# A change to a kernel

A Trainium2 kernel in Tile for eight cores. Each change is traced through the code before it is run; then its result is given, and at the end why.

## The inputs

From the reference program:

~~~python
D_MODEL = 1024
BATCH = 1
SEQ = 2048
DEPTH = 1
MIX_WIDTH = D_MODEL
ATT_WIDTH = MIX_WIDTH // 2
CONV_WIDTH = MIX_WIDTH - ATT_WIDTH
ATT_HEADS = 4
ATT_DH = ATT_WIDTH // (2 * ATT_HEADS)
ATT_VH = 2 * ATT_DH
CONV_GROUPS = 8
CONV_K = 3
D_FF = ((8 * D_MODEL // 3 + 255) // 256) * 256
N_BUCKETS = 32
MAX_DISTANCE = 128
Q_BLOCK = 128
EPS = 1e-6
IN_WIDTH = 3 * ATT_WIDTH + 3 * CONV_WIDTH
kernel_name = 'hybrid_diffattn_shortconv_encoder'
_drawn_inputs = setup_float32
def setup_float32(seed: int = 0) -> dict:
    key = jax.random.key(0)
    ks = jax.random.split(key, 20)
    f32 = jnp.float32
    nrm = lambda k, shape, scale: jax.random.normal(k, shape, f32) * scale
    return {
        'x': jax.random.normal(ks[0], (BATCH, SEQ, D_MODEL), f32),
        'norm_mix_g': 1.0 + nrm(ks[1], (DEPTH, D_MODEL), 0.02),
        'w_in': nrm(ks[2], (DEPTH, D_MODEL, IN_WIDTH), D_MODEL ** -0.5),
        'lambda_q1': nrm(ks[3], (DEPTH, ATT_DH), 0.1),
        'lambda_k1': nrm(ks[4], (DEPTH, ATT_DH), 0.1),
        'lambda_q2': nrm(ks[5], (DEPTH, ATT_DH), 0.1),
        'lambda_k2': nrm(ks[6], (DEPTH, ATT_DH), 0.1),
        'subln_g': 1.0 + nrm(ks[7], (DEPTH, ATT_VH), 0.02),
        'rel_bias': nrm(ks[8], (N_BUCKETS, ATT_HEADS), 0.5),
        'conv_w': nrm(ks[9], (DEPTH, CONV_K, CONV_WIDTH), CONV_K ** -0.5),
        'w_out': nrm(ks[10], (DEPTH, MIX_WIDTH, D_MODEL), MIX_WIDTH ** -0.5),
        'norm_ffn_g': 1.0 + nrm(ks[11], (DEPTH, D_MODEL), 0.02),
        'w_gate': nrm(ks[12], (DEPTH, D_MODEL, D_FF), D_MODEL ** -0.5),
        'w_up': nrm(ks[13], (DEPTH, D_MODEL, D_FF), D_MODEL ** -0.5),
        'w_down': nrm(ks[14], (DEPTH, D_FF, D_MODEL), D_FF ** -0.5),
        'final_g': 1.0 + nrm(ks[15], (D_MODEL,), 0.02),
    }
def setup_float32(seed=0):
    import zlib
    import numpy as np
    out = dict(_drawn_inputs(seed))
    spreads = {}
    factors = {'lambda_q1': 4.691,
     'lambda_k1': 3.414,
     'lambda_q2': 8.0,
     'subln_g': 5.848,
     'norm_ffn_g': 4.87,
     'final_g': 2.859}
    for name, (base, spread) in spreads.items():
        noise = np.random.default_rng([zlib.crc32(name.encode()), seed]).standard_normal(out[name].shape)
        drawn = base * np.exp(spread * noise) if base else spread * noise
        out[name] = __import__('jax').numpy.asarray(drawn.astype(out[name].dtype))
    for name, factor in factors.items():
        out[name] = (out[name] * factor).astype(out[name].dtype)
    return out
def setup_inputs():
    return {k: jnp.asarray(v).astype(jnp.bfloat16) for k, v in setup_float32(0).items()}
~~~

## The kernel

This version passes the check below. Parts that the changes do not touch are left out, as marked.

~~~python
import math
from contextlib import ExitStack
import numpy as np
import ml_dtypes
import concourse.bass as bass
import concourse.tile as tile
from concourse import mybir
from concourse.bass_isa import ReduceOp
from concourse.libnrt import PhysicalAddress, get_dma_mask_from_physical, logical_to_physical_core_id
F32 = mybir.dt.float32
BF = mybir.dt.bfloat16
ACT = mybir.ActivationFunctionType
OP = mybir.AluOpType
AX = mybir.AxisListType
ET = mybir.EngineType
D, S, R = 1024, 2048, 256
H, NF, DFF = 4, 22, 2816
EPS = 1e-6
VP = 130
VO, QO, NO, CW = R, R + 2 * VP, 2 * R + 2 * VP, 2 * R + 2 * VP + 4
SAFE = 56.0
EVERY = [list(range(8))]
def input_shard_spec():
    return {}
def _bucket(rel):
    n_half, max_exact = 16, 8
    ret = np.where(rel > 0, n_half, 0).astype(np.int32)
    n = np.abs(rel).astype(np.int32)
    nf = np.maximum(n, 1).astype(np.float32)
    large = max_exact + (
        np.log(nf / np.float32(max_exact)) / np.float32(math.log(128 / max_exact)) * np.float32(n_half - max_exact)
    ).astype(np.int32)
    large = np.minimum(large, n_half - 1)
    return ret + np.where(n < max_exact, n, large)
# ... lines 35 to 49 left out
def kernel(tc, ins, outs):
    nc = tc.nc
    out = outs[0][:]
    ins = {k: v[:] for k, v in ins.items()}
# ... lines 54 to 56 left out
    ident_d = nc.inline_tensor(np.eye(128, dtype=np.float32).astype(ml_dtypes.bfloat16), name="ident")
    scratch = nc.dram_tensor("bias_rows", [128, 512], BF)
# ... lines 59 to 63 left out
    base = (pid // 4) * 4
    with ExitStack() as st:
        cp = st.enter_context(tc.sbuf_pool(name="const", bufs=1))
        wp = st.enter_context(tc.sbuf_pool(name="wts", bufs=10))
        ps = st.enter_context(tc.psum_pool(name="ps", bufs=3))
# ... lines 69 to 72 left out
        x_sb = cp.tile([128, 2, D], BF, name="x_sb")
        xh = wk.tile([2, D], BF, name="xh", tag="oz")
        core = cp.tile([128, 32], F32, name="core")
        ident = cp.tile([128, 128], BF, name="ident")
        vec = ap.tile([32, 128], BF, name="vec")
        relb = cp.tile([32, 1], BF, name="relb")
        far = cp.tile([128, 2], BF, name="far")
        onehot = ap.tile([32, 512], BF, name="onehot")
        relrow = cp.tile([1, 32], BF, name="relrow")
        lam_v = ap.tile([128, 4, 64], BF, name="lam_v")
        fg = cp.tile([128, D], BF, name="fg")
        for rt in range(2):
# ... lines 85 to 87 left out
        def load_w(src):
            t = wp.tile([128, 8, 512], BF, name="w", tag="w")
            nc.sync.dma_start(out=t[:, :, : src.shape[-1]], in_=src)
            return t
# ... lines 92 to 102 left out
        def big():
            return ps.tile([128, 2, 512], F32, name="s", tag="s")
        def bank(i):
            return ps.tile([128, 512], F32, name=f"acc{i}", tag=f"acc{i}", bufs=1)
        warm = wk.tile([128, 512], BF, name="warm", tag="sg")
        nc.vector.memset(warm[:], 0.0)
        def busy(n):
            wps = bank(1)
            for _ in range(n):
                nc.tensor.matmul(wps[:], warm[:, 0:128], warm[:], start=True, stop=True)
# ... lines 113 to 120 left out
        mhalf = cp.tile([128, 2], F32, name="mhalf")
        nc.gpsimd.memset(mhalf[:], -0.5)
        ones = cp.tile([128, 1], BF, name="ones")
        nc.gpsimd.memset(ones[:], 1.0)
        euler = cp.tile([128, 1], F32, name="euler")
        nc.gpsimd.memset(euler[:], math.e)
        def rstd_of(dst, a, b, p=128):
            m = wk.tile([128, 1], F32, name="m", tag="m", bufs=4)
            nc.vector.scalar_tensor_tensor(out=m[:p, :], in0=a, scalar=EPS, in1=b, op0=OP.add, op1=OP.add)
            return nc.gpsimd.tensor_tensor(out=dst, in0=m[:p, :], in1=mhalf[:p, 0:1], op=OP.pow)
        def sq_act(src, acc_out, n=D):
            s_ = wk.tile([128, 512], BF, name="sqa", tag="sqa")
            nc.scalar.activation(s_[: src.shape[0], : src.shape[1]], src, ACT.Square, scale=n**-0.5, accum_out=acc_out)
        def sq_dve(src, acc_out, n=D):
            s_ = wk.tile([128, 512], BF, name="sqd", tag="sqd")
            nc.vector.scalar_tensor_tensor(
                out=s_[: src.shape[0], : src.shape[1]], in0=src, scalar=1.0 / n, in1=src, op0=OP.mult, op1=OP.mult,
                accum_out=acc_out,
            )
        ss = cp.tile([128, 3, 2], F32, name="ss")
        rstd = cp.tile([128, 4], F32, name="rstd")
        u = wk.tile([128, 2, D], BF, name="u", tag="P")
        uh = wk.tile([2, D], BF, name="uh", tag="oz")
        uT = ap.tile([128, 8, R + 2], BF, name="uT")
        gm = cp.tile([128, 32], F32, name="gm")
        def norm_sums(rt):
            sq_act(x_sb[:, rt, 0:512], ss[:, rt, 0:1])
            sq_dve(x_sb[:, rt, 512:1024], ss[:, rt, 1:2])
            rstd_of(rstd[:, rt : rt + 1], ss[:, rt, 0:1], ss[:, rt, 1:2])
        def norm_T(rt):
            nc.vector.tensor_scalar_mul(u[:, rt, :], x_sb[:, rt, :], rstd[:, rt : rt + 1])
            tp = ps.tile([128, 8, 128], BF, name="tp", tag="s")
            for t in range(8):
                nc.tensor.transpose(tp[:, t, :], u[:, rt, t * 128 : (t + 1) * 128], ident[:])
            return tp
        def norm_g(rt, tp):
            for a in (0, 4):
                nc.vector.tensor_tensor(
                    out=uT[:, a : a + 4, 1 + rt * 128 : 1 + (rt + 1) * 128],
                    in0=tp[:, a : a + 4, :],
                    in1=gm[:, a : a + 4].unsqueeze(2).to_broadcast([128, 4, 128]),
                    op=OP.mult,
                )
        vps = ps.tile([128, 32], BF, name="vps", tag="s")
# ... lines 165 to 179 left out
        def after_norms(ins_):
            tc.add_manual_dep(
                ins_.ins, halo_pow.ins.name,
                mybir.DependencyInfo(mybir.DependencyClass.NoSync, mybir.DependencyReason.DATA), reason="norms first",
            )
        kv = wk.tile([128, 8, CW], BF, name="kv", tag="P")
        kva = ap.tile([128, 8, CW], BF, name="kva")
# ... lines 187 to 190 left out
        for rt in range(2):
# ... lines 192 to 199 left out
        for hp in range(2):
            if hp == 1:
                rows = ap.tile([128, 512], BF, name="rows")
# ... lines 203 to 206 left out
                W = ap.tile([128, 384], BF, name="W")
# ... lines 208 to 210 left out
                hps = ps.tile([128, 64], BF, name="hps", tag="acc0", bufs=1)
                tph = hps[:, 0:16].rearrange("p (t i) -> p t i", t=8)
                vps = hps[:, 32:64]
                for t in range(8):
                    nc.tensor.transpose(tph[:, t, :], uh[:, t * 128 : (t + 1) * 128], ident[0:2, 0:2])
                nc.tensor.transpose(vps[:, 0:29], vec[0:29, :], ident[0:29, 0:29])
                for i, col in ((0, 0), (1, R + 1)):
                    nc.vector.tensor_tensor(
                        out=uT[:, :, col : col + 1], in0=tph[:, :, i : i + 1], in1=gm[:, 0:8].unsqueeze(2), op=OP.mult
                    )
                nc.vector.tensor_copy(out=gm[:, 8:29], in_=vps[:, 8:29])
            p_ = big()
            for i in range(2):
                h = hp * 2 + i
                for t in range(8):
                    nc.tensor.matmul(
                        p_[:, i, 0:R], w_q[:, t, h * 128 : (h + 1) * 128], uT[:, t, 1 : R + 1], start=t == 0, stop=t == 7
                    )
            for d, eng in ((0, nc.scalar.mul), (1, nc.vector.tensor_scalar_mul)):
                eng(ks[:, d, hp * 2 : hp * 2 + 2, QO : QO + R], p_[:, :, 0:R], 0.125)
        oa = [ap.tile([128, 8, 128], F32, name=f"oa{rt}") for rt in range(2)]
        sqs = oa[0][:].rearrange("p s r -> p (s r)").bitcast(BF).rearrange("p (j h r) -> p j h r", j=2, h=H)
        for j, o_ in ((0, 0), (1, QO)):
            nc.gpsimd.tensor_tensor(
                out=sqs[:, j], in0=ks[:, 0, :, o_ : o_ + R], in1=ks[:, 0, :, o_ : o_ + R], op=OP.mult
            )
        fb = cp.tile([128, 2], F32, name="fb")
        dfar = cp.tile([128, 1], F32, name="dfar")
        nb = cp.tile([128, 5], F32, name="nb")
        farb = cp.tile([128, 16], F32, name="farb")
        lc = cp.tile([128, 1], F32, name="lc")
        nc.vector.tensor_copy(out=fb[:], in_=far[:])
        nc.vector.tensor_sub(dfar[:], fb[:, 0:1], fb[:, 1:2])
        nc.vector.tensor_scalar(
            out=farb[:], in0=core[:, 0:16], scalar1=dfar[:], scalar2=fb[:, 1:2], op0=OP.mult, op1=OP.add
        )
        nc.vector.tensor_scalar_mul(nb[:, 4:5], fb[:, 1:2], -1.0)
        for i, col in ((0, 0), (2, 1)):
            nc.vector.tensor_scalar(
                out=nb[:, i : i + 2], in0=core[:, 16 + i : 18 + i], scalar1=fb[:, col : col + 1], scalar2=-1.0,
                op0=OP.mult, op1=OP.mult,
            )
        lp = cp.tile([128, 2, 64], F32, name="lp")
        ls = cp.tile([128, 2], F32, name="ls")
        nlam = cp.tile([128, 1], F32, name="nlam")
        nc.vector.tensor_mul(lp[:, 0, :], lam_v[:, 0, :], lam_v[:, 1, :])
        nc.vector.tensor_mul(lp[:, 1, :], lam_v[:, 2, :], lam_v[:, 3, :])
        nc.vector.tensor_reduce(out=ls[:], in_=lp[:], axis=AX.X, op=OP.add)
        lim = cp.tile([1, 2], F32, name="lim")
        nc.vector.tensor_reduce(out=lim[:, 0:1], in_=relrow[:], axis=AX.X, op=OP.max)
        nc.vector.tensor_reduce(out=lim[:, 1:2], in_=relrow[:], axis=AX.X, op=OP.min)
        nc.vector.scalar_tensor_tensor(
            out=lim[:, 0:1], in0=lim[:, 1:2], scalar=-1.0, in1=lim[:, 0:1], op0=OP.mult, op1=OP.max
        )
        nc.vector.tensor_scalar(out=lim[:, 0:1], in0=lim[:, 0:1], scalar1=-2.0, scalar2=SAFE, op0=OP.mult, op1=OP.add)
        nc.vector.tensor_scalar_max(lim[:, 0:1], lim[:, 0:1], 0.0)
        nc.vector.tensor_mul(lim[:, 1:2], lim[:, 0:1], lim[:, 0:1])
        nc.vector.tensor_scalar_mul(gm[:, 29:30], gm[:, 28:29], 0.8)
        for rt in range(2):
            p_ = big()
            for t in range(8):
                nc.tensor.matmul(
                    p_[:, 0, :], uT[:, t, 1 + rt * 128 : 129 + rt * 128], w_v[:, t, :], start=t == 0, stop=t == 7
                )
            for d, eng in ((0, nc.scalar.copy), (1, nc.vector.tensor_copy)):
                eng(
                    out=ks[:, d, :, VO + rt * VP : VO + rt * VP + 128],
                    in_=p_[:, 0, :].rearrange("p (h e) -> p h e", h=H),
                )
        norms = ps.tile([128, H, 2, 2], F32, name="norms", tag="acc0", bufs=1)
        for h in range(H):
            for j in range(2):
                for rt in range(2):
                    nc.tensor.matmul(
                        norms[:, h, j, rt : rt + 1], sqs[:, j, h, rt * 128 : (rt + 1) * 128], ones[:], start=True, stop=True
                    )
        nc.vector.tensor_copy(
            out=ks[:, :, :, NO : NO + 4].rearrange("p d h (j t) -> p d h j t", j=2),
            in_=norms[:].unsqueeze(1).to_broadcast([128, 2, H, 2, 2]),
        )
        with tc.collective(replica_groups=EVERY, shared_outs=[kva[:]], sems=1) as cc:
            inc = cc.remote_dma_broadcast_einops(
                kva[:], kv[:], remote_sem=cc.sems[0], rearrange="R p S f -> S p R f"
            )
            cc.wait_inc(cc.sems[0], inc, acquire=[kva[:]])
        trigger = cc.last_trigger.ins
        def gate(dma):
            tc.add_manual_dep(
                dma.ins, trigger.name,
                mybir.DependencyInfo(mybir.DependencyClass.Sync, mybir.DependencyReason.DATA), reason="behind the gather",
            )
        w_bg = wp.tile([128, 8, 512], BF, name="w", tag="w")
# ... lines 303 to 308 left out
        for i in range(6):
            sl = slice(i * 512, min(DFF, (i + 1) * 512))
            w_g.append(load_w(wgr[:, :, sl]))
            w_u.append(load_w(wur[:, :, sl]))
        wdr = w_down.rearrange("(t p) n -> p t n", p=128)
        w_d = []
        for i in range(6):
            t = wp.tile([128, 4, D], BF, name="w", tag="w")
            n = min(4, NF - 4 * i)
            nc.sync.dma_start(out=t[:, :n, :], in_=wdr[:, 4 * i : 4 * i + n, :])
            w_d.append(t)
        gate(nc.gpsimd.dma_start(out=fg[:], in_=ins["final_g"].unsqueeze(0).to_broadcast([128, D])))
        mixT = cp.tile([128, 8, R], BF, name="mixT")
        c4 = cp.tile([128, 4, R], F32, name="c4", tag="x1")
        for ct in range(4):
            if ct == 1:
                expW = ap.tile([128, 384], BF, name="expW")
                EP = ap.tile([128, 2, 128], BF, name="EP")
                EN = ap.tile([128, 2, 128], BF, name="EN")
                nc.scalar.activation(expW[:], W[:], ACT.Exp, bias=nb[:, 4:5])
                nc.scalar.activation(lc[:], dfar[:], ACT.Exp)
                for a in range(2):
                    nc.scalar.activation(EP[:, a, :], W[:, 256:384], ACT.Exp, bias=nb[:, a : a + 1], scale=core[:, 16 + a : 17 + a])
                    nc.scalar.activation(EN[:, a, :], W[:, 0:128], ACT.Exp, bias=nb[:, 2 + a : 3 + a], scale=core[:, 18 + a : 19 + a])
                nc.scalar.activation(ls[:], ls[:], ACT.Exp)
                E = ap.tile([128, 2, 2, 2, 2, 128], BF, name="E")
                after_norms(nc.gpsimd.memset(E[:], 1.0))
                for rt in range(2):
                    for sl in range(2):
                        for kt in range(2):
                            for m in range(2):
                                b = 2 * sl + kt - 2 * m - rt
                                dst = E[:, rt, sl, kt, m, :]
                                if abs(b) <= 1:
                                    nc.gpsimd.tensor_copy(out=dst, in_=expW[:, (1 - b) * 128 : (2 - b) * 128])
                                elif b < 0:
                                    nc.gpsimd.tensor_copy(out=dst, in_=lc[:].to_broadcast([128, 128]))
            p_ = big()
            for half, w_ in ((0, w_cg), (1, w_hv)):
                for t in range(8):
                    nc.tensor.matmul(
                        p_[:, half, 0 : R + 2], w_[:, t, ct * 128 : (ct + 1) * 128], uT[:, t, :], start=t == 0, stop=t == 7
                    )
            if ct == 2:
                n8 = cp.tile([128, 2], BF, name="n8")
                nc.vector.tensor_reduce(
                    out=n8[:], in_=kva[:, :, NO : NO + 4].rearrange("p r (j t) -> p j r t", j=2), axis=AX.XY, op=OP.max
                )
                nmx = ps.tile([1, 2, 128], F32, name="nmx", tag="acc0", bufs=1)
                for j in range(2):
                    nc.tensor.matmul(nmx[:, j, :], n8[:, j : j + 1], ident[:], start=True, stop=True)
                most = cp.tile([1, 3], F32, name="most")
                safe = cp.tile([1, 1], mybir.dt.int32, name="safe")
                nc.vector.tensor_reduce(out=most[:, 0:2], in_=nmx[:], axis=AX.X, op=OP.max)
                nc.vector.tensor_mul(most[:, 2:3], most[:, 0:1], most[:, 1:2])
                nc.vector.tensor_tensor(out=safe[:], in0=most[:, 2:3], in1=lim[:, 1:2], op=OP.is_le)
                qT = ap.tile([128, 2, 4, 128], BF, name="qT")
                nc.vector.tensor_copy(
                    out=qT[:].rearrange("p t m r -> p m t r"),
                    in_=kva[:, bass.ds(base, 4), QO : QO + R].rearrange("p m (t r) -> p m t r", t=2),
                )
            cg = wk.tile([128, R + 2], F32, name="cg", tag="cg")
            g_ = wk.tile([128, R + 2], F32, name="g_", tag="g_")
            nc.scalar.copy(out=cg[:], in_=p_[:, 0, 0 : R + 2])
            nc.vector.tensor_mul(g_[:], cg[:], p_[:, 1, 0 : R + 2])
            nc.scalar.mul(c4[:, ct, :], g_[:, 0:R], gm[:, 16 + ct : 17 + ct])
            for k in (1, 2):
                nc.vector.scalar_tensor_tensor(
                    out=c4[:, ct, :], in0=g_[:, k : k + R], scalar=gm[:, 16 + 4 * k + ct : 17 + 4 * k + ct],
                    in1=c4[:, ct, :], op0=OP.mult, op1=OP.add,
                )
        nc.vector.tensor_sub(nlam[:], ls[:, 1:2], ls[:, 0:1])
        nc.vector.tensor_scalar_add(nlam[:], nlam[:], -(0.8 - 0.6))
        ot = [ap.tile([128, 8, 128], F32, name=f"ot{rt}") for rt in range(2)]
        for rt in range(2):
            after_norms(nc.gpsimd.memset(ot[rt][:], 0.0))
        def guarded():
            S2 = [wk.tile([128, 4, 2, 512], F32, name="S2", tag="P") for _ in range(2)]
            ea = oa[0]
            pbuf = oa[1][:].rearrange("p s r -> p (s r)").bitcast(BF).rearrange("p (i c k) -> p i c k", i=2, c=2)
            mx = wk.tile([128, 2, 256], F32, name="mx", tag="oz")
            zs = wk.tile([128, 2, 256], F32, name="zs", tag="oz")
            ed = wk.tile([128, 128], F32, name="ed", tag="sqa")
            o2 = wk.tile([128, 256], F32, name="o2", tag="o")
            r2 = wk.tile([128, 256], F32, name="r2", tag="o")
            for rt in range(2):
                for sl in range(2):
                    for kt in range(2):
                        for m in range(2):
                            b = 2 * sl + kt - 2 * m - rt
                            dst = ea[:, sl * 4 + kt * 2 + m, :]
                            if abs(b) <= 1:
                                nc.gpsimd.tensor_scalar(
                                    out=dst, in0=W[:, (1 - b) * 128 : (2 - b) * 128], scalar1=fb[:, 1:2], scalar2=None,
                                    op0=OP.subtract,
                                )
                            elif b < 0:
                                nc.gpsimd.tensor_copy(out=dst, in_=dfar[:].to_broadcast([128, 128]))
                            else:
                                nc.gpsimd.memset(dst, 0.0)
                for a in range(2):
                    w0, col, i = (256, 16 + a, a) if rt == 0 else (0, 18 + a, 2 + a)
                    nc.gpsimd.tensor_scalar(
                        out=ed[:], in0=W[:, w0 : w0 + 128], scalar1=core[:, col : col + 1], scalar2=nb[:, i : i + 1],
                        op0=OP.mult, op1=OP.add,
                    )
                    for r in range(8):
                        s_ = big()
                        for kt in range(2):
                            for c in range(2):
                                nc.tensor.matmul(
                                    s_[:, c, kt * R : (kt + 1) * R],
                                    kva[c * 64 : (c + 1) * 64, r, kt * 128 : (kt + 1) * 128],
                                    qT[c * 64 : (c + 1) * 64, rt, 2 * a : 2 * a + 2, :].rearrange("p m r -> p (m r)"),
                                    start=True, stop=True,
                                )
                        nc.vector.tensor_scalar_add(S2[r // 4][:, r % 4], s_[:], farb[:, a * 8 + r : a * 8 + r + 1])
                    for h in range(2):
                        for c in range(2):
                            own = S2[h][:, 2 * a : 2 * a + 2, c, :]
                            nc.vector.scalar_tensor_tensor(
                                out=own, in0=ea[:].rearrange("p (s f) r -> p s (f r)", s=2),
                                scalar=core[:, 21 + h : 22 + h], in1=own, op0=OP.mult, op1=OP.add,
                            )
                        t = (4 * h + 2 * a + (7 if rt == 0 else 2)) % 8
                        edge = S2[t // 4][:, t % 4, :, 256:384] if rt == 0 else S2[t // 4][:, t % 4, :, 128:256]
                        nc.vector.scalar_tensor_tensor(
                            out=edge, in0=ed[:].unsqueeze(1).to_broadcast([128, 2, 128]), scalar=core[:, 21 + h : 22 + h],
                            in1=edge, op0=OP.mult, op1=OP.add,
                        )
                    def over_keys(dst, op, red):
                        for h in range(2):
                            for c in range(2):
                                nc.vector.tensor_reduce(
                                    out=(dst if h == 0 else zs if dst is mx else mx)[:, c, :],
                                    in_=S2[h][:, :, c, :].rearrange("p r (k q) -> p q r k", k=2), axis=AX.XY, op=op,
                                )
                        nc.vector.tensor_tensor(out=dst[:], in0=mx[:], in1=zs[:], op=op)
                        other = zs if dst is mx else mx
                        nc.gpsimd.partition_all_reduce(other[:], dst[:], 128, red)
                        return other
                    top = over_keys(mx, OP.max, ReduceOp.max)
                    for h in range(2):
                        for kt in range(2):
                            part = S2[h][:, :, :, kt * 256 : (kt + 1) * 256]
                            nc.gpsimd.tensor_tensor(
                                out=part, in0=part, in1=top[:].unsqueeze(1).to_broadcast([128, 4, 2, 256]), op=OP.subtract
                            )
                        flat = S2[h][:].rearrange("p r c k -> p (r c k)")
                        nc.gpsimd.tensor_tensor(out=flat, in0=euler[:].to_broadcast([128, 4096]), in1=flat, op=OP.pow)
                    tot = over_keys(mx, OP.add, ReduceOp.add)
                    op_ = bank(0)
                    for r in range(8):
                        pb = pbuf[:, r % 2]
                        nc.gpsimd.tensor_copy(out=pb, in_=S2[r // 4][:, r % 4])
                        for kt in range(2):
                            nc.tensor.matmul(
                                op_[:].rearrange("p (c q) -> p c q", c=2), kva[:, r, VO + kt * VP : VO + kt * VP + 128],
                                pb[:, :, kt * 256 : (kt + 1) * 256], start=r == 0 and kt == 0, stop=r == 7 and kt == 1,
                            )
                    nc.vector.reciprocal(tot[:], tot[:])
                    nc.vector.tensor_tensor(out=mx[:], in0=op_[:].rearrange("p (c q) -> p c q", c=2), in1=tot[:], op=OP.mult)
                    nc.vector.scalar_tensor_tensor(
                        out=o2[:], in0=mx[:, 1, :], scalar=nlam[:, 0:1], in1=mx[:, 0, :], op0=OP.mult, op1=OP.add
                    )
                    nc.vector.tensor_mul(mx[:, 0, :], o2[:], o2[:])
                    nc.gpsimd.partition_all_reduce(r2[:], mx[:, 0, :], 128, ReduceOp.add)
                    nc.vector.tensor_scalar(out=r2[:], in0=r2[:], scalar1=1.0 / 128, scalar2=EPS, op0=OP.mult, op1=OP.add)
                    nc.gpsimd.tensor_tensor(out=r2[:], in0=r2[:], in1=mhalf[:, 0:1].to_broadcast([128, 256]), op=OP.pow)
                    nc.vector.tensor_mul(o2[:], o2[:], r2[:])
                    nc.vector.tensor_scalar_mul(
                        ot[rt][:, bass.ds(base + 2 * a, 2), :], o2[:].rearrange("p (m r) -> p m r", m=2), gm[:, 29:30]
                    )
            for kt in range(2):
                nc.gpsimd.memset(kva[:, :, VO + kt * VP : VO + kt * VP + 128], 0.0)
            for t, v in ((qT, 0.0), (farb, 0.0), (E, 1.0), (EP, 1.0), (EN, 1.0)):
                nc.gpsimd.memset(t[:], v)
        ok = nc.values_load(safe[:], engines=[ET.PE, ET.DVE, ET.Pool], min_val=0, max_val=1)
        with tc.If(ok < 1):
            guarded()
        def scores(rt, a, r, P):
            s_ = big()
            for kt in range(2):
                for c in range(2):
                    nc.tensor.matmul(
                        s_[:, c, kt * R : (kt + 1) * R],
                        kva[c * 64 : (c + 1) * 64, r, kt * 128 : (kt + 1) * 128],
                        qT[c * 64 : (c + 1) * 64, rt, 2 * a : 2 * a + 2, :].rearrange("p m r -> p (m r)"),
                        start=True,
                        stop=True,
                    )
            nc.scalar.activation(P[:, r, :, :], s_[:], ACT.Exp, bias=farb[:, a * 8 + r : a * 8 + r + 1])
        def near(rt, a, P):
            own = P[:, bass.ds(base + 2 * a, 2), :, :]
            e = E[:, rt].rearrange("p s k m r -> p s (k m r)").unsqueeze(2).to_broadcast([128, 2, 2, 512])
            nc.vector.tensor_tensor(out=own, in0=own, in1=e, op=OP.mult)
            if rt == 0:
                edge, tab = P[:, bass.ds((base + 2 * a + 7) % 8, 1), :, 256:384], EP
            else:
                edge, tab = P[:, bass.ds((base + 2 * a + 2) % 8, 1), :, 128:256], EN
            edge = edge.rearrange("p o c q -> p (o c) q")
            nc.vector.tensor_tensor(
                out=edge, in0=edge, in1=tab[:, a, :].unsqueeze(1).to_broadcast([128, 2, 128]), op=OP.mult
            )
        def values(r, m, P, acc):
            for kt in range(2):
                first, last = r == 0 and kt == 0, r == 7 and kt == 1
                for c in range(2):
                    nc.tensor.matmul(
                        acc[m][:, c * 129 : (c + 1) * 129],
                        P[:, r, c, kt * R + m * 128 : kt * R + (m + 1) * 128],
                        kva[:, r, VO + kt * VP : VO + kt * VP + 129],
                        start=first and c == 0,
                        stop=last,
                        skip_group_check=True,
                    )
        def evac(acc):
            oz = wk.tile([128, 2, 2, 129], F32, name="oz", tag="oz")
            for m in range(2):
                nc.vector.tensor_copy(out=oz[:, m], in_=acc[m][:, 0:258].rearrange("p (c e) -> p c e", c=2))
            return [oz[:, m] for m in range(2)]
        def combine(ozs):
            n = len(ozs)
            z = wk.tile([128, 2, 2], F32, name="z", tag="z")
            o = wk.tile([128, 2, 128], F32, name="o", tag="o")
            so = wk.tile([128, 2], F32, name="so", tag="so")
            so2 = wk.tile([128, 2], F32, name="so2", tag="so2")
            for m, oz in enumerate(ozs):
                nc.vector.reciprocal(z[:, m, :], oz[:, :, 128])
            nc.vector.tensor_scalar_mul(z[:, 0:n, 1], z[:, 0:n, 1], nlam[:, 0:1])
            for m, oz in enumerate(ozs):
                nc.vector.tensor_scalar_mul(o[:, m, :], oz[:, 0, 0:128], z[:, m, 0:1])
# ... lines 541 to 544 left out
            nc.vector.tensor_scalar_add(so2[:, 0:n], so[:, 0:n], EPS)
            nc.gpsimd.tensor_tensor(out=so2[:, 0:n], in0=so2[:, 0:n], in1=mhalf[:, 0:n], op=OP.pow)
            return [(o[:, m, :], so2[:, m : m + 1]) for m in range(n)]
        def to_out(rt, a, res):
            an = wk.tile([128, 2, 128], BF, name="an", tag="an")
            tp = ps.tile([128, 2, 128], BF, name="tpa", tag="s")
            for m, (o, r_) in enumerate(res):
                nc.vector.tensor_scalar_mul(an[:, m, :], o, r_)
                nc.tensor.transpose(tp[:, m, :], an[:, m, :], ident[:])
            dst = ot[rt][:, bass.ds(base + 2 * a, 2), :]
            nc.vector.scalar_tensor_tensor(
                out=dst, in0=tp[:], scalar=gm[:, 29:30], in1=dst, op0=OP.mult, op1=OP.add
            )
        swap_scope = ExitStack()
# ... lines 559 to 561 left out
        def exchange(rt):
            inc = swap.remote_dma_broadcast_einops(
                oa[rt][:], ot[rt][:], remote_sem=swap.sems[rt], rearrange="R p S f -> S p R f"
            )
            swap.wait_inc(swap.sems[rt], inc, acquire=[oa[rt][:]])
        def receive(rt):
            nc.vector.tensor_copy(out=mixT[:, 0:4, rt * 128 : (rt + 1) * 128], in_=oa[rt][:, bass.ds(base, 4), :])
        passes = [(0, 0), (0, 1), (1, 0), (1, 1)]
        plan = [(), (0, 1, 2), (3, 4, 5), (6, 7)]
        Pp = resp = None
        bgp = [bank(0), bank(1)]
        for n, (rt, a) in enumerate(passes):
            P = wk.tile([128, 8, 2, 512], BF, name="P", tag="P")
            acc = None
            for g in range(4):
                for r in (2 * g, 2 * g + 1):
                    scores(rt, a, r, P)
                if n == 0:
                    for ct in ((), (0,), (1, 2), (3,))[g]:
                        for t in range(8):
                            nc.tensor.matmul(
                                bgp[ct // 2][:, ct % 2 * R : (ct % 2 + 1) * R], w_bg[:, t, ct * 128 : (ct + 1) * 128],
                                uT[:, t, 1 : R + 1], start=t == 0, stop=t == 7,
                            )
                else:
                    if g == 1:
                        acc = [bank(0), bank(1)]
                    for r in plan[g]:
                        for m in range(2):
                            values(r, m, Pp, acc)
                    if g == 2 and resp is not None:
                        to_out(*passes[n - 2], resp)
                        if n == 3:
                            exchange(0)
            if n == 0:
                for i in range(2):
                    nc.vector.tensor_mul(
                        mixT[:, 4 + 2 * i : 6 + 2 * i, :], c4[:, 2 * i : 2 * i + 2, :],
                        bgp[i][:].rearrange("p (c r) -> p c r", c=2),
                    )
# ... lines 602 to 609 left out
        x1 = cp.tile([128, 2, D], F32, name="x1", tag="x1")
        zT = cp.tile([128, 8, R], BF, name="zT")
        hid = cp.tile([128, NF, R], BF, name="hid")
        po = [None, None]
        nc.scalar.activation(lc[:], mhalf[:, 0:1], ACT.Silu)
        def proj(rt, es, first, last):
            if first:
                po[rt] = big()
            for n in range(2):
                for i, e in enumerate(es):
                    nc.tensor.matmul(
                        po[rt][:, n, :], mixT[:, e, rt * 128 : (rt + 1) * 128], w_o[n][:, e, :],
                        start=first and i == 0, stop=last and i == len(es) - 1,
                    )
        def residual(rt):
            for n in range(2):
                sl = slice(n * 512, (n + 1) * 512)
                nc.vector.tensor_tensor(out=x1[:, rt, sl], in0=po[rt][:, n, :], in1=x_sb[:, rt, sl], op=OP.add)
                sq_act(x1[:, rt, sl], ss[:, rt, n : n + 1])
            rstd_of(rstd[:, rt : rt + 1], ss[:, rt, 0:1], ss[:, rt, 1:2])
        def scale(rt):
            u2 = wk.tile([128, D], BF, name="u2", tag="P")
            nc.vector.tensor_scalar_mul(u2[:, 0:512], x1[:, rt, 0:512], rstd[:, rt : rt + 1])
            nc.scalar.mul(u2[:, 512:1024], x1[:, rt, 512:1024], rstd[:, rt : rt + 1])
            return u2
        def turn(u2):
            tp = ps.tile([128, 8, 128], BF, name="tp2", tag="s")
            for t in range(8):
                nc.tensor.transpose(tp[:, t, :], u2[:, t * 128 : (t + 1) * 128], ident[:])
            return tp
        def gain(rt, tp):
            for a in (0, 4):
                nc.vector.tensor_tensor(
                    out=zT[:, a : a + 4, rt * 128 : (rt + 1) * 128],
                    in0=tp[:, a : a + 4, :],
                    in1=gm[:, 8 + a : 12 + a].unsqueeze(2).to_broadcast([128, 4, 128]),
                    op=OP.mult,
                )
        def ffn_mm(fs, c0, c1):
            n, w = len(fs), c1 - c0
            p_ = big()
            for half, wl in ((0, w_g), (1, w_u)):
                for i, f in enumerate(fs):
                    w_, o_ = wl[f // 4], (f % 4) * 128
                    for t in range(8):
                        nc.tensor.matmul(
                            p_[:, half, i * w : (i + 1) * w], w_[:, t, o_ : o_ + 128], zT[:, t, c0:c1],
                            start=t == 0, stop=t == 7,
                        )
            return p_, fs, c0, c1
        def glu(args):
            p_, fs, c0, c1 = args
            n, w = len(fs), c1 - c0
            sg = wk.tile([128, 512], BF, name="sg", tag="sg")
            nc.scalar.activation(sg[:, 0 : n * w], p_[:, 0, 0 : n * w], ACT.Silu)
            nc.vector.tensor_tensor(
                out=hid[:, fs[0] : fs[0] + n, c0:c1], in0=sg[:, 0 : n * w].rearrange("p (a b) -> p a b", a=n),
                in1=p_[:, 1, 0 : n * w].rearrange("p (a b) -> p a b", a=n), op=OP.mult,
            )
        def early(f):
            return ffn_mm((f, f + 1), 0, 128)
        proj(0, (4, 5, 6, 7), True, False)
        proj(0, (0, 1, 2, 3), False, True)
        residual(0)
        acc = [bank(0), bank(1)]
        av = [acc[m][:, 0:258].rearrange("p (c e) -> p c e", c=2) for m in range(2)]
        for r in range(8):
            values(r, 0, Pp, acc)
        to_out(1, 0, resp)
        u2 = scale(0)
        for r in range(8):
            values(r, 1, Pp, acc)
# ... lines 682 to 709 left out
        sa.close()
        wk = st.enter_context(tc.sbuf_pool(name="work2", bufs=2, reuse_waits="tile"))
        for f in range(12, NF, 2):
            glu(ffn_mm((f, f + 1), 0, R))
        og = out[0].rearrange("(r t p) d -> t p r d", r=8, t=2)
        shapes = [([128, 8, 512], BF), ([128, 8, 258], F32)] * 2
        got = [wk.tile(sh, dt, name=f"got{k}", bufs=1) for k, (sh, dt) in enumerate(shapes)]
        send = [wk.tile([128, sh[2]], dt, name=f"send{k}", bufs=1) for k, (sh, dt) in enumerate(shapes)]
        full = [wk.tile([128, 8, D], BF, name=f"full{rt}", bufs=1) for rt in range(2)]
# ... lines 719 to 739 left out
        def finish(rt, slots):
            for r in slots:
                left = send[2 * rt][:] if r == 0 else got[2 * rt][:, r, :]
                right = send[2 * rt + 1] if r == 0 else got[2 * rt + 1][:, r]
                by = right[:, 256:257]
                nc.vector.tensor_scalar_mul(full[rt][:, r, 0:512], left, by)
                nc.vector.tensor_scalar_mul(full[rt][:, r, 512:1024], right[:, 0:256].bitcast(BF), by)
            a, b = slots[0], slots[-1] + 1
            eng = nc.sync if slots[0] in (0, 3) else nc.scalar
            eng.dma_start(out=og[rt][:, a:b], in_=full[rt][:, a:b, :])
        def finish_all(rt):
            with tc.If(pid == 0):
                for slots in ((0,), (1, 2), (3, 4), (5, 6, 7)):
                    finish(rt, slots)
        for rt in range(2):
            x2 = wk.tile([128, D], F32, name="x2", tag="x2")
# ... lines 756 to 775 left out
~~~

## The check

Each version is built for the chip and then run in the instruction-level simulator with its race detector on. The run must end, and the outputs must be finite and agree with the reference within bounds. A version can fail by a data race, a semaphore race, a deadlock, NaN or inf, wrong values, a read of memory that it has not written, or a refusal by the build. The simulator fills memory that was never written with NaN and refuses most reads of bytes that still belong to an earlier tile. Tile gives a tile its slot at its first write; tiles of one tag take their slots in the order in which the code first writes them, while other ready work may be reordered; a deadlock over slots is found when the kernel is built. The race detector takes semaphore waits and drains, with what follows from them, as order. Queue order serves between TensorE's matmuls and transposes, except in the row-tile case below; on another engine it does not order a compute instruction's write after an earlier compute instruction's read, whatever the distance. It also counts as data races, when nothing orders them, two engines on one PSUM bank and 32-partition quadrant, reads included; two matmuls from different row tiles of one tiling mode into one bank and quadrant; and two Pool instructions in which different Q7 cores both read or both write the same 16 partitions, the cores being counted from each operand's start partition. A wait on an engine's compute instruction covers its earlier compute instructions. Most reads of SBUF or PSUM bytes last written under another tensor's name are refused, padding included.

## Change 1, to the kernel above

~~~diff
--- before.py
+++ after.py
@@ -318,71 +318,63 @@
             nc.sync.dma_start(out=t[:, :n, :], in_=wdr[:, 4 * i : 4 * i + n, :])
             w_d.append(t)
         gate(nc.gpsimd.dma_start(out=fg[:], in_=ins["final_g"].unsqueeze(0).to_broadcast([128, D])))
+        nc.scalar.activation(ls[:], ls[:], ACT.Exp)
+        nc.scalar.activation(lc[:], dfar[:], ACT.Exp)
+        nc.vector.tensor_sub(nlam[:], ls[:, 1:2], ls[:, 0:1])
+        nc.vector.tensor_scalar_add(nlam[:], nlam[:], -(0.8 - 0.6))
+        expW = ap.tile([128, 384], BF, name="expW")
+        EP = ap.tile([128, 2, 128], BF, name="EP")
+        EN = ap.tile([128, 2, 128], BF, name="EN")
         mixT = cp.tile([128, 8, R], BF, name="mixT")
         c4 = cp.tile([128, 4, R], F32, name="c4", tag="x1")
-        for ct in range(4):
-            if ct == 1:
-                expW = ap.tile([128, 384], BF, name="expW")
-                EP = ap.tile([128, 2, 128], BF, name="EP")
-                EN = ap.tile([128, 2, 128], BF, name="EN")
-                nc.scalar.activation(expW[:], W[:], ACT.Exp, bias=nb[:, 4:5])
-                nc.scalar.activation(lc[:], dfar[:], ACT.Exp)
-                for a in range(2):
-                    nc.scalar.activation(EP[:, a, :], W[:, 256:384], ACT.Exp, bias=nb[:, a : a + 1], scale=core[:, 16 + a : 17 + a])
-                    nc.scalar.activation(EN[:, a, :], W[:, 0:128], ACT.Exp, bias=nb[:, 2 + a : 3 + a], scale=core[:, 18 + a : 19 + a])
-                nc.scalar.activation(ls[:], ls[:], ACT.Exp)
-                E = ap.tile([128, 2, 2, 2, 2, 128], BF, name="E")
-                after_norms(nc.gpsimd.memset(E[:], 1.0))
-                for rt in range(2):
-                    for sl in range(2):
-                        for kt in range(2):
-                            for m in range(2):
-                                b = 2 * sl + kt - 2 * m - rt
-                                dst = E[:, rt, sl, kt, m, :]
-                                if abs(b) <= 1:
-                                    nc.gpsimd.tensor_copy(out=dst, in_=expW[:, (1 - b) * 128 : (2 - b) * 128])
-                                elif b < 0:
-                                    nc.gpsimd.tensor_copy(out=dst, in_=lc[:].to_broadcast([128, 128]))
+        def conv_mm(ct):
             p_ = big()
             for half, w_ in ((0, w_cg), (1, w_hv)):
                 for t in range(8):
                     nc.tensor.matmul(
                         p_[:, half, 0 : R + 2], w_[:, t, ct * 128 : (ct + 1) * 128], uT[:, t, :], start=t == 0, stop=t == 7
                     )
-            if ct == 2:
-                n8 = cp.tile([128, 2], BF, name="n8")
-                nc.vector.tensor_reduce(
-                    out=n8[:], in_=kva[:, :, NO : NO + 4].rearrange("p r (j t) -> p j r t", j=2), axis=AX.XY, op=OP.max
-                )
-                nmx = ps.tile([1, 2, 128], F32, name="nmx", tag="acc0", bufs=1)
-                for j in range(2):
-                    nc.tensor.matmul(nmx[:, j, :], n8[:, j : j + 1], ident[:], start=True, stop=True)
-                most = cp.tile([1, 3], F32, name="most")
-                safe = cp.tile([1, 1], mybir.dt.int32, name="safe")
-                nc.vector.tensor_reduce(out=most[:, 0:2], in_=nmx[:], axis=AX.X, op=OP.max)
-                nc.vector.tensor_mul(most[:, 2:3], most[:, 0:1], most[:, 1:2])
-                nc.vector.tensor_tensor(out=safe[:], in0=most[:, 2:3], in1=lim[:, 1:2], op=OP.is_le)
-                qT = ap.tile([128, 2, 4, 128], BF, name="qT")
-                nc.vector.tensor_copy(
-                    out=qT[:].rearrange("p t m r -> p m t r"),
-                    in_=kva[:, bass.ds(base, 4), QO : QO + R].rearrange("p m (t r) -> p m t r", t=2),
-                )
+            return p_
+        def conv_taps(ct, p_):
             cg = wk.tile([128, R + 2], F32, name="cg", tag="cg")
             g_ = wk.tile([128, R + 2], F32, name="g_", tag="g_")
             nc.scalar.copy(out=cg[:], in_=p_[:, 0, 0 : R + 2])
             nc.vector.tensor_mul(g_[:], cg[:], p_[:, 1, 0 : R + 2])
-            nc.scalar.mul(c4[:, ct, :], g_[:, 0:R], gm[:, 16 + ct : 17 + ct])
+            nc.vector.tensor_scalar_mul(c4[:, ct, :], g_[:, 0:R], gm[:, 16 + ct : 17 + ct])
             for k in (1, 2):
                 nc.vector.scalar_tensor_tensor(
                     out=c4[:, ct, :], in0=g_[:, k : k + R], scalar=gm[:, 16 + 4 * k + ct : 17 + 4 * k + ct],
                     in1=c4[:, ct, :], op0=OP.mult, op1=OP.add,
                 )
-        nc.vector.tensor_sub(nlam[:], ls[:, 1:2], ls[:, 0:1])
-        nc.vector.tensor_scalar_add(nlam[:], nlam[:], -(0.8 - 0.6))
+        conv_taps(0, conv_mm(0))
+        nc.scalar.activation(expW[:], W[:], ACT.Exp, bias=nb[:, 4:5])
+        for a in range(2):
+            nc.scalar.activation(EP[:, a, :], W[:, 256:384], ACT.Exp, bias=nb[:, a : a + 1], scale=core[:, 16 + a : 17 + a])
+            nc.scalar.activation(EN[:, a, :], W[:, 0:128], ACT.Exp, bias=nb[:, 2 + a : 3 + a], scale=core[:, 18 + a : 19 + a])
+        cp1 = conv_mm(1)
+        n8 = cp.tile([128, 2], BF, name="n8")
+        nc.vector.tensor_reduce(
+            out=n8[:], in_=kva[:, :, NO : NO + 4].rearrange("p r (j t) -> p j r t", j=2), axis=AX.XY, op=OP.max
+        )
+        nmx = ps.tile([1, 2, 128], F32, name="nmx", tag="acc0", bufs=1)
+        for j in range(2):
+            nc.tensor.matmul(nmx[:, j, :], n8[:, j : j + 1], ident[:], start=True, stop=True)
+        most = cp.tile([1, 3], F32, name="most")
+        safe = cp.tile([1, 1], mybir.dt.int32, name="safe")
+        nc.vector.tensor_reduce(out=most[:, 0:2], in_=nmx[:], axis=AX.X, op=OP.max)
+        nc.vector.tensor_mul(most[:, 2:3], most[:, 0:1], most[:, 1:2])
+        nc.vector.tensor_tensor(out=safe[:], in0=most[:, 2:3], in1=lim[:, 1:2], op=OP.is_le)
+        qT = ap.tile([128, 2, 4, 128], BF, name="qT")
+        nc.vector.tensor_copy(
+            out=qT[:].rearrange("p t m r -> p m t r"),
+            in_=kva[:, bass.ds(base, 4), QO : QO + R].rearrange("p m (t r) -> p m t r", t=2),
+        )
+        cp2 = conv_mm(2)
         ot = [ap.tile([128, 8, 128], F32, name=f"ot{rt}") for rt in range(2)]
         for rt in range(2):
             after_norms(nc.gpsimd.memset(ot[rt][:], 0.0))
         def guarded():
+            banks = [bank(0), bank(1)]
             S2 = [wk.tile([128, 4, 2, 512], F32, name="S2", tag="P") for _ in range(2)]
             ea = oa[0]
             pbuf = oa[1][:].rearrange("p s r -> p (s r)").bitcast(BF).rearrange("p (i c k) -> p i c k", i=2, c=2)
@@ -413,16 +405,18 @@
                         op0=OP.mult, op1=OP.add,
                     )
                     for r in range(8):
-                        s_ = big()
                         for kt in range(2):
                             for c in range(2):
                                 nc.tensor.matmul(
-                                    s_[:, c, kt * R : (kt + 1) * R],
+                                    banks[c][:, kt * R : (kt + 1) * R],
                                     kva[c * 64 : (c + 1) * 64, r, kt * 128 : (kt + 1) * 128],
                                     qT[c * 64 : (c + 1) * 64, rt, 2 * a : 2 * a + 2, :].rearrange("p m r -> p (m r)"),
                                     start=True, stop=True,
                                 )
-                        nc.vector.tensor_scalar_add(S2[r // 4][:, r % 4], s_[:], farb[:, a * 8 + r : a * 8 + r + 1])
+                        for c in range(2):
+                            nc.vector.tensor_scalar_add(
+                                S2[r // 4][:, r % 4, c, :], banks[c][:], farb[:, a * 8 + r : a * 8 + r + 1]
+                            )
                     for h in range(2):
                         for c in range(2):
                             own = S2[h][:, 2 * a : 2 * a + 2, c, :]
@@ -457,7 +451,7 @@
                         flat = S2[h][:].rearrange("p r c k -> p (r c k)")
                         nc.gpsimd.tensor_tensor(out=flat, in0=euler[:].to_broadcast([128, 4096]), in1=flat, op=OP.pow)
                     tot = over_keys(mx, OP.add, ReduceOp.add)
-                    op_ = bank(0)
+                    op_ = banks[0]
                     for r in range(8):
                         pb = pbuf[:, r % 2]
                         nc.gpsimd.tensor_copy(out=pb, in_=S2[r // 4][:, r % 4])
@@ -481,11 +475,23 @@
                     )
             for kt in range(2):
                 nc.gpsimd.memset(kva[:, :, VO + kt * VP : VO + kt * VP + 128], 0.0)
-            for t, v in ((qT, 0.0), (farb, 0.0), (E, 1.0), (EP, 1.0), (EN, 1.0)):
+            for t, v in ((qT, 0.0), (farb, 0.0), (expW, 1.0), (lc, 1.0), (EP, 1.0), (EN, 1.0)):
                 nc.gpsimd.memset(t[:], v)
         ok = nc.values_load(safe[:], engines=[ET.PE, ET.DVE, ET.Pool], min_val=0, max_val=1)
         with tc.If(ok < 1):
             guarded()
+        E = ap.tile([128, 2, 2, 2, 2, 128], BF, name="E")
+        after_norms(nc.gpsimd.memset(E[:], 1.0))
+        for rt in range(2):
+            for sl in range(2):
+                for kt in range(2):
+                    for m in range(2):
+                        b = 2 * sl + kt - 2 * m - rt
+                        dst = E[:, rt, sl, kt, m, :]
+                        if abs(b) <= 1:
+                            nc.gpsimd.tensor_copy(out=dst, in_=expW[:, (1 - b) * 128 : (2 - b) * 128])
+                        elif b < 0:
+                            nc.gpsimd.tensor_copy(out=dst, in_=lc[:].to_broadcast([128, 128]))
         def scores(rt, a, r, P):
             s_ = big()
             for kt in range(2):
@@ -576,6 +582,12 @@
             for g in range(4):
                 for r in (2 * g, 2 * g + 1):
                     scores(rt, a, r, P)
+                    if n == 0 and r == 0:
+                        conv_taps(1, cp1)
+                    if n == 0 and r == 1:
+                        conv_taps(2, cp2)
+                if n == 0 and g == 0:
+                    conv_taps(3, conv_mm(3))
                 if n == 0:
                     for ct in ((), (0,), (1, 2), (3,))[g]:
                         for t in range(8):
~~~

### Trace

1. The diff, hunk by hunk.
- Hunk 1a: `ls`/`lc` exponentials and `nlam` move ahead of the convolution. `expW`, `EP`, `EN` are declared there.
- Hunk 1b: the `ct` loop becomes `conv_mm` (PSUM tag "s") and `conv_taps` (tags "cg", "g_"; `c4`). The first tap goes from `nc.scalar.mul` to `nc.vector.tensor_scalar_mul`. Before the If come `conv_taps(0, conv_mm(0))`, `cp1`, the safe test (`n8`, `nmx` in tag "acc0", `most`, `safe`), `qT`, and `cp2`.
- Hunk 1c and hunk 2: `guarded` takes `banks` from acc0/acc1 in place of `big()`.
- Hunk 3: `op_ = banks[0]`.
- Hunk 4: the closing memsets reset `expW` and `lc` in place of `E`; `E` is built after the If.
- Hunk 5: `conv_taps(1)`, `conv_taps(2)` and `conv_taps(3, conv_mm(3))` go into pass 0.

2. Hunk 1a. `nc.scalar.activation(ls[:], ls[:], ACT.Exp)` reads what the `tensor_reduce` into `ls` wrote; `dfar` comes from `tensor_sub`. Both are earlier under the same names. `nlam` is written before either user, `guarded` or `combine`. `lc` is next written by the Silu activation, far below the copies into `E`; Tile tracks that write after read. This closes.

3. Hunk 1b, operands. `tensor_scalar_mul(c4[:, ct, :], g_[:, 0:R], gm[...])` has an SBUF input and output of 256 float32 and a [128,1] float32 scalar, legal on VectorE. The Trainium skill's VectorE page warns that a same-engine read after write needs a semaphore; Tile generates it through its dependency tracking, as it does for the taps that read `c4` back. For `ct=0` the scalar column is 16, then 20 and 24; for `ct=3` it is 19, 23, 27. All lie within 8..28, which the `gm[:, 8:29]` copy wrote. Values are unchanged.

4. PSUM slots of tag "s": three slots, two banks each, so six banks, and acc0 and acc1 make eight. Can the longer lives of `cp1` and `cp2` deadlock? First writes in code order are conv 0, `cp1`, `cp2`, scores r=0, scores r=1, conv 3, scores r=2.
- Conv 0 takes slot A and frees it after the multiply in `conv_taps(0)`.
- `cp1` and `cp2` take B and C.
- Scores r=0 takes A, with no need of B or C.
- `conv_taps(1, cp1)` frees B; it needs `cg` and `g_`, whose earlier use ended with conv 0.
- Scores r=1 can take B, or A after its Exp. `conv_taps(2, cp2)` frees C, and conv 3 has a free slot.

No tile waits on something written behind it. In the last trip, g=3, three slots rotate as before.

5. Would `guarded` break that count? At the If, B and C are live. The former `s_ = big()` is replaced by `banks[c]`, so the branch requests nothing of tag "s". `acc0` was last `nmx`, released by the `tensor_reduce` into `most`, on which `safe` and therefore the branch depend. The visible `acc1` user before is `busy`, which writes and has no later reader shown. `bgp` is first written at g=1, after the branch. No cycle follows.

6. Bank conflicts inside `guarded`. Keys on partitions 0:64 write `banks[0]`, and 64:128 write `banks[1]`; both kt blocks of one row tile share a bank, columns 0:256 and 256:512. Different row tiles therefore never share a bank. The r=1 matmuls follow the VectorE reads of r=0 through tracked dependencies. `start=True` at kt=1 clears bits only, according to the Trainium skill's PSUM page, so kt=0 data stays. `op_` then starts with its first 512-column matmul and stops at r=7, kt=1; the next `a` rewrites the bank after VectorE read `op_` into `mx`. S2 gets `[128,512]` per c, matching `banks[c][:]`.

7. Meaning of the reset. After a taken branch, `expW` and `lc` are 1.0, so the copies make all of `E` one, the memset leaves the rest one, and `EP`/`EN` are one. That equals the former state. `guarded` reads `W`, `fb`, `nb`, `dfar`, not `expW`, `lc` or `E`, so nothing is destroyed early.

8. Branch not taken: could Pool read `expW` unordered with ScalarE's write, because the wait sits with the skipped memset? `EP` has the same shape in the earlier version: ScalarE writes it, Pool resets it in the branch, and VectorE reads it after. Here the reader is Pool itself. Tile schedules an If as a discrete unit and generates all semaphores, so the dependency must hold on both paths. The printed lines do not show where the wait is put; a small risk stays.

9. `E` after the If. `after_norms(nc.gpsimd.memset(E[:], 1.0))` adds a NoSync edge to `halo_pow`, now from behind the branch. The target is earlier in code, so the edge points the right way. Every element is memset before the copies, all on 128 partitions from partition 0, so each Q7 core stays on its own sixteen. b=-1 reads `expW[256:384]`, b=1 reads 0:128, inside 384. `near` itself is printed; its call for pass 0 is probably among the left-out lines, and `E` precedes the pass loop.

10. Weights. `w_cg` and `w_hv` are now held until `conv_mm(3)`, beyond the If, while loads in tag "w" are written before it. Is that a circular wait? `w_bg` already lived until pass 0, and ten slots cannot hold the eighteen FFN tiles, so later loads already needed releases behind the If. `conv_mm(3)` needs `uT`, `w_cg`, `w_hv` and one "s" slot, all earlier; no later load is required. The loads merely start later.

11. Gather and safe test. `n8` and `qT` read `kva` after `cc.wait_inc(..., acquire=[kva[:]])`. The broadcast sends `kv`, which is written before it, so likely no core waits for another's later step. `qT` is complete before scores r=0.

12. Pass 0. All four `c4` slices are written by g=0; the multiply with `bgp` after g=3 reads them afterwards. `x1` shares the tag and first writes later still. ScalarE reads bank 0 of each conv tile and VectorE reads bank 1, so they do not meet in a bank.

13. Weighing. No fault was followed to the end. The riskiest new access is Pool's read of `expW` after the conditional reset; Tile's dependency on ScalarE's write should order it. The slot count is closed by `banks = [bank(0), bank(1)]` and by `conv_taps(1, cp1)` placed before scores r=1. The forecast is a pass, with residual doubt over dependencies across the If.

Verdict before the run: it passes the check (chance of passing: 82 in 100).

### Result

The version passed the check.

## Why change 1 passed

A near version deadlocked:

~~~text
concourse.bass_interp.DeadlockException: Deadlock detected!
Tile s_606 (needed by I-589, BassTileConditionalBlock from kernel.py::478) is waiting for a slot of tag 's' (without tag= or offset=, a tile's tag is its name) of pool 'ps' (bufs=3); only 2 of that tag's slots are held (by s_527, s_556), but this control-flow block can't start until as many are free as its body uses.
Tile w_462 (needed by I-463, InstDMACopy from kernel.py::90) is waiting for a slot of tag 'w' (without tag= or offset=, a tile's tag is its name) of pool 'wts' (bufs=10); all of that tag's slots are held by w_167, w_337, w_446, w_448, w_450, w_452, w_454, w_456, w_458, w_460.
[cut]
~~~

From that version to this one:

~~~diff
--- before.py
+++ after.py
@@ -375,4 +375,5 @@
             after_norms(nc.gpsimd.memset(ot[rt][:], 0.0))
         def guarded():
+            banks = [bank(0), bank(1)]
             S2 = [wk.tile([128, 4, 2, 512], F32, name="S2", tag="P") for _ in range(2)]
             ea = oa[0]
@@ -405,14 +406,16 @@
                     )
                     for r in range(8):
-                        s_ = big()
                         for kt in range(2):
                             for c in range(2):
                                 nc.tensor.matmul(
-                                    s_[:, c, kt * R : (kt + 1) * R],
+                                    banks[c][:, kt * R : (kt + 1) * R],
                                     kva[c * 64 : (c + 1) * 64, r, kt * 128 : (kt + 1) * 128],
                                     qT[c * 64 : (c + 1) * 64, rt, 2 * a : 2 * a + 2, :].rearrange("p m r -> p (m r)"),
                                     start=True, stop=True,
                                 )
-                        nc.vector.tensor_scalar_add(S2[r // 4][:, r % 4], s_[:], farb[:, a * 8 + r : a * 8 + r + 1])
+                        for c in range(2):
+                            nc.vector.tensor_scalar_add(
+                                S2[r // 4][:, r % 4, c, :], banks[c][:], farb[:, a * 8 + r : a * 8 + r + 1]
+                            )
                     for h in range(2):
                         for c in range(2):
@@ -449,5 +452,5 @@
                         nc.gpsimd.tensor_tensor(out=flat, in0=euler[:].to_broadcast([128, 4096]), in1=flat, op=OP.pow)
                     tot = over_keys(mx, OP.add, ReduceOp.add)
-                    op_ = bank(0)
+                    op_ = banks[0]
                     for r in range(8):
                         pb = pbuf[:, r % 2]
~~~

The riskiest point is the count of PSUM slots of tag "s" at `with tc.If(ok < 1):`. The pool gives that tag three slots (`bufs=3`). The change takes `cp1 = conv_mm(1)` and `cp2 = conv_mm(2)` before the branch and reads them only in pass 0, through `conv_taps(1, cp1)` and `conv_taps(2, cp2)`. Two slots are therefore held across the branch.

The near version still wrote `s_ = big()` inside `guarded`. Its message says only 2 slots were held, by s_527 and s_556, likely `cp1` and `cp2`, "but this control-flow block can't start until as many are free as its body uses". The rule comes from the message: the body's slots must be free before the block starts. One free slot was too few, and the holders' readers stand behind the block. The wait of w_462 for a slot of tag 'w' is likely a consequence, since `conv_mm(3)`, behind the branch, still reads `w_cg` and `w_hv`.

Here `banks = [bank(0), bank(1)]` moves the scores to acc0 and acc1, and `op_ = banks[0]` reuses one, so the body asks nothing of "s". `nmx` leaves acc0 before `safe` exists, and `bgp` is first written later. `banks[c]` also keeps the two row tiles in separate banks.

On a chip. No chip run of this version is shown, and a pass in the simulator leaves that open.

The trace in hindsight. The forecast was right. Step 5 decided it: in the branch "`banks[c]`" replaces `big()`, so it "requests nothing of tag "s"". Step 4 counts the PSUM banks correctly: six for "s", two for acc0 and acc1. Step 2 is false in "`lc` is next written by the Silu activation, far below the copies into `E`": `guarded` first writes it, through `(lc, 1.0)` in its closing memsets, before those copies; step 7 has this right. The pass settles for the check the doubt of steps 8 and 13 about Pool reading `expW` after the branch. Whether the taken branch ran is not shown. Step 9 guesses that `near` for pass 0 is called in left-out lines.

To carry over. When a change keeps pool tiles live across a Tile If, count the slots that the If's body needs of the same tag: by the message they must be free before the block starts, so a holder whose reader comes after the block can deadlock the build.
